# Two-layer trunk: SSD and gated delta mixers, adaptive modulation, gated MLPs

A Trainium2 kernel in raw Bass, and a series of changes to it. Each change is traced through the code, then its result is given.

The kernel is written with explicit engine queues and semaphores: SP loads weight blocks into the four-slot ring `raw`, and PE, ACT, DVE and Pool each run their own program. In the SSD mixer, `groups` runs eight groups on each of these four engines, each with three token chunks, where `u(c)` equals 3g + c. PE transposes the chunks into PSUM banks 0 to 2, builds the decay segments in bank 3 and the outputs in banks 4 to 6, while ACT copies and exponentiates, Pool forms weighted inputs, and DVE combines and gates. Between these steps PE also works off the remaining modulation weights: ten `ada_block` calls per group accumulate rows in bank 0, `ada_rows` copies them to `arow`, `ada_columns` transposes them back into bank 0, and `ada_bias` adds the bias into `ada`. The semaphores `ada_used`, `ada_row`, `ada_tr` and `ada_ready` order these four steps, and each wait carries a count computed from the group number.

## The inputs

The reference program's inputs, by name, type and shape:

~~~text
x_prompt: float32 [1, 128, 1024]
x_sample: float32 [1, 256, 1024]
state_ssd_fwd: float32 [1, 1, 32, 64, 128]
state_ssd_bwd: float32 [1, 1, 32, 64, 128]
state_gdn_fwd: float32 [1, 1, 16, 128, 128]
state_gdn_bwd: float32 [1, 1, 16, 128, 128]
c: float32 [1, 1024]
c_ctx: float32 [1024]
w_ada: float32 [2, 1024, 6144]
b_ada: float32 [2, 6144]
ln_g: float32 [2, 2, 1024]
ln_b: float32 [2, 2, 1024]
ssd_w_in: float32 [1, 1024, 6208]
ssd_conv_w: float32 [1, 3, 4096]
ssd_conv_b: float32 [1, 4096]
ssd_dt_bias: float32 [1, 2, 32]
ssd_a_log: float32 [1, 2, 32]
ssd_d: float32 [1, 32]
ssd_norm_w: float32 [1, 2048]
ssd_w_out: float32 [1, 2048, 1024]
gdn_w_in: float32 [1, 1024, 6208]
gdn_conv_w: float32 [1, 3, 4096]
gdn_dt_bias: float32 [1, 2, 16]
gdn_a_log: float32 [1, 2, 16]
gdn_norm_w: float32 [1, 128]
gdn_w_out: float32 [1, 2048, 1024]
ffn_w_up: float32 [2, 1024, 5632]
ffn_conv_w: float32 [2, 3, 3, 2816]
ffn_conv_b: float32 [2, 2816]
ffn_w_down: float32 [2, 2816, 1024]
~~~

## The kernel

This version passes the check below. Parts that the changes do not touch are left out, as marked.

~~~python
from contextlib import ExitStack
import concourse.bass as bass
from concourse import mybir
F32 = mybir.dt.float32
F32R = mybir.dt.float32r
BF16 = mybir.dt.bfloat16
ALU = mybir.AluOpType
ACT = mybir.ActivationFunctionType
AX_X = mybir.AxisListType.X
P = 128
DEPTH = 2
D = 1024
DT = D // P
TOK = 384
NCH = TOK // P
CTX, LAT1, LAT2 = range(NCH)
GRID_W = 64
GRID_H = 256 // GRID_W
N_IN = 49
CONV_T = 32
GATE_T = 16
N_OUT = 2 * DT
FF = 2816
FF_T = FF // P
N_DOWN = 2 * DT
KT_IN = DT
KT_DOWN = FF_T // 2
ADA_T = 6 * DT
ALPHA = 4.0 ** 0.25
LN_EPS = 1e-5
RMS_EPS = 1e-6
SSD_H, SSD_P, SSD_G = 32, 64, 8
GDN_H, GDN_KH = 16, 8
LEVELS = 7
RAW = 4
ADA_1 = 2 * DT
SPL = 2
VEC = {}
# ... lines 39 to 44 left out
NVEC = _at
MASKS = ("ident", "le", "ge", "gt", "lt", "ones")
class Idx:
    def __init__(self, base, i=None, step=0):
        self.base, self.i, self.step = base, i, step
    def __mul__(self, n):
        return Idx(self.base * n, self.i, self.step * n)
    def __add__(self, n):
        return Idx(self.base + n, self.i, self.step)
    @property
    def val(self):
        return self.base if self.i is None else self.i * self.step + self.base
    def mod(self, m):
        assert self.i is None or self.step % m == 0
        return self.base % m
    def div(self, m):
        assert self.i is None or self.step % m == 0
        return Idx(self.base // m, self.i, self.step // m)
# ... lines 63 to 72 left out
    def __init__(self, name, kind, n, kt, src, raw0, own0):
        self.name, self.kind, self.n, self.kt, self.src = name, kind, n, kt, src
        self.raw0, self.own0 = raw0, own0
def trunk(nc, io):
    ctx = ExitStack()
    with ctx:
        def sem(name):
            return ctx.enter_context(nc.semaphore(name))
        top = [(nc.sbuf_base + 31) // 32 * 32]
        WORD = {F32: 4, F32R: 4, BF16: 2}
        def nbytes(shape, dt):
            n = WORD[dt]
            for x in shape[1:]:
                n *= x
            return (n + 31) // 32 * 32
# ... lines 88 to 99 left out
        ZW = 2 * ADA_1 - 2
# ... lines 101 to 124 left out
        def mask(name):
            return masks[:, MASKS.index(name), :]
        def v(name):
            a, b = VEC[name]
            return vec[:, a:b]
# ... lines 130 to 132 left out
        ps = ctx.enter_context(nc.psum_tensor("ps", [P, 8, 512], F32))
        order, raw_n, own_n = [], 0, {"ada": 0, "split": 0}
        for name, kind, n, kt, src in (
                ("ada_first", "ada", ADA_1, KT_IN, io["w_ada"][0]),
                ("ssd_in", "split", N_IN, KT_IN, io["w_in"][0]),
                ("ada_rest0", "ada", ADA_T - ADA_1, KT_IN, io["w_ada"][0][ADA_1:ADA_T]),
                ("ada_rest1", "ada", ADA_T, KT_IN, io["w_ada"][1]),
                ("ssd_out", "split", N_OUT, KT_IN, io["w_out"][0]),
# ... lines 141 to 154 left out
        cond_zero, cond_silu = sem("cond_zero"), sem("cond_silu")
        ada_row, ada_tr = sem("ada_row"), sem("ada_tr")
        ada_ready = sem("ada_ready")
        h_mod, h_hi, h_lo = sem("h_mod"), sem("h_hi"), sem("h_lo")
        centre = sem("centre")
# ... lines 160 to 178 left out
        def used(b):
            for p in order:
                if p.raw0 <= b < p.raw0 + p.n:
                    return (ada_used if p.kind == "ada" else lo_ready), p.own0 + b - p.raw0
# ... lines 183 to 194 left out
        def split_hi(act, p, j):
            b, s = j + p.raw0, j + p.own0
            act.wait_ge(raw_in[b.mod(RAW)], ((b.div(RAW) + 1) * 16).val)
            act.wait_ge(blk_done, (s + 1).val)
            act.activation(whi[:, s.mod(SPL), 0:p.kt * P], raw[:, b.mod(RAW), 0:p.kt * P], ACT.Copy).then_inc(hi_ready, 1)
        def split_lo(pool, p):
            def one(j):
                b, s = j + p.raw0, j + p.own0
                pool.wait_ge(hi_ready, (s + 1).val)
                pool.tensor_tensor(wlo[:, s.mod(SPL), 0:p.kt * P], raw[:, b.mod(RAW), 0:p.kt * P],
                                   whi[:, s.mod(SPL), 0:p.kt * P].bitcast(F32), ALU.subtract).then_inc(lo_ready, 1)
            steps(pool, 0, p.n, one)
# ... lines 207 to 223 left out
        def tile_done(eng, p, t, q=1):
            eng.wait_ge(blk_done, ((t + 1) * q + (p.own0 + SPL)).val)
# ... lines 226 to 230 left out
                def both(s):
                    split(s + 2)
                    evacuate(s)
# ... lines 234 to 237 left out
        def busy(pe, bank, n):
            for k in range(n):
                pe.matmul(ps[:, bank, :], ident, masks[:, 1:5, :], start=True, stop=True)
        ada_flat = ada[:, :, :, :].rearrange("p l n c -> p (l n) c")
        arow = put("arow", [P, P], F32)
        def ada_block(pe, b, bank, k, n):
            pe.wait_ge(raw_in[b.mod(RAW)], ((b.div(RAW) + 1) * 16).val)
            for t in range(DT):
                mm = pe.matmul(ps[0:2 * n, bank, 0:P], scond[:, t, ZW - 2 * k:ZW - 2 * k + 2 * n],
                               raw[:, b.mod(RAW), t * P:(t + 1) * P],
                               start=(k == 0 and t == 0), stop=(k == n - 1 and t == DT - 1))
            mm.then_inc(ada_used, 1)
        def ada_columns(pe, n, bank):
            pe.matmul(ps[:, bank, 0:2 * n], arow[0:2 * n, :], ident[0:2 * n, 0:2 * n], start=True, stop=True).then_inc(ada_tr, 1)
        def ada_bias(dve, bank, first, n):
            return dve.tensor_tensor(ada_flat[:, bass.ds(first, n), :],
                                     ps[:, bank, 0:2 * n].rearrange("p (n c) -> p n c", c=2),
                                     v("b_ada")[:, bass.ds(first, n)].unsqueeze(2).to_broadcast([P, n, 2]), ALU.add)
        def ada_scale(dve, lay, part):
            w = ada[:, lay, part * DT:(part + 1) * DT, :]
            return dve.tensor_scalar(w, w, 1.0, None, ALU.add)
        def ada_first_pe(pe):
            pe.wait_ge(cond_silu, 1)
            for j in range(ADA_1):
                ada_block(pe, Idx(j), 5, j, ADA_1)
            pe.wait_ge(ada_row, 1)
            ada_columns(pe, ADA_1, 5)
        def ada_rows(act, bank, n):
            act.activation(arow[0:2 * n, :], ps[0:2 * n, bank, 0:P], ACT.Copy).then_inc(ada_row, 1)
        def ada_first_act(act):
            act.wait_ge(ada_used, ADA_1)
            ada_rows(act, 5, ADA_1)
        def ada_first_dve(dve):
            dve.wait_ge(ada_tr, 1)
            ada_bias(dve, 5, 0, ADA_1).then_inc(ada_ready, 1)
            dve.wait_ge(ada_ready, 1)
            ada_scale(dve, 0, 1).then_inc(ada_ready, 1)
        ADA_STEPS = 2 + SSD_G + 3
        SEQS = ((0, P, 0), (P, TOK, 1))
        def modulate_hi(act, m):
            lay, part = m // 2, 3 * (m % 2)
            act.wait_ge(ada_ready, ADA_STEPS if m else 2)
            for t in range(DT):
                act.wait_ge(ln_x, DT * (m - 1) + t + 1) if m else (act.wait_ge(x_in, 16) if t == 0 else None)
# ... lines 282 to 286 left out
        def modulate_lo(dve, m):
            lay, part = m // 2, 3 * (m % 2)
            dve.wait_ge(ada_ready, ADA_STEPS if m else 2)
            for t in range(DT):
                dve.wait_ge(ln_x, DT * (m - 1) + t + 1) if m else (dve.wait_ge(x_in, 16) if t == 0 else None)
# ... lines 292 to 299 left out
        def h_ready(pe, m):
            pe.wait_ge(h_hi, DT * (m + 1))
            pe.wait_ge(h_lo, DT * (m + 1))
# ... lines 303 to 340 left out
            def conv_centre(t):
                tile_done(act, p, t)
                act.wait_ge(conv_silu, (t + (32 * lay + 1)).val)
                act.activation(evac[:, t.mod(2), :], ps[:, t.mod(4), 0:TOK], ACT.Identity,
                               bias=cb[:, bass.ds(t.val, 1)], scale=cw[:, t.val, 1:2]).then_inc(centre, 1)
            def silu(t):
                act.wait_ge(conv_done, (t + (36 * lay + 4 + 1)).val)
                act.activation(proj[:, t.val, :], evac[:, t.mod(2), :], ACT.Silu).then_inc(conv_silu, 1)
            def conv_tile(t):
                conv_centre(t)
                silu(t + (-1))
            def gate_tile(t):
                tile_done(act, p, t)
                act.activation(proj[:, t.val, :], ps[:, t.mod(4), 0:TOK], ACT.Silu).then_inc(gate_done, 1)
            def first_gate(t):
                silu(t + (-1))
                gate_tile(t)
# ... lines 358 to 380 left out
        def back_pe(pe, name, n, rhi, rlo):
            p = phase[name]
            multiply(pe, p, 0, p.n, 2, rhi, rlo, gated, 10 * n, 2)
        def back_act(act, name, n):
            p, lay, part = phase[name], n // 2, 2 + 3 * (n % 2)
            def gate_out(j):
# ... lines 387 to 394 left out
                i.then_inc(gated, 1)
            act.wait_ge(ada_ready, ADA_STEPS)
            staggered(act, p, lambda j: split_hi(act, p, j), [(0, p.n, gate_out)])
        def back_dve(dve, n):
            def add(t):
                dve.wait_ge(gated, (t + (10 * n + 2 + 1)).val)
                dve.scalar_tensor_tensor(xr[:, t.val, :], xr[:, t.val, :], ALPHA, evac[:, t.mod(2), :],
                                         ALU.mult, ALU.add).then_inc(resid, 1)
            steps(dve, 0, DT, add)
        def up_pe(pe, lay):
            h_ready(pe, 2 * lay + 1)
            multiply(pe, phase[f"up{lay}"], 0, 2 * FF_T, 1, hhi, hlo, up_out, 48 * lay, 4)
# ... lines 407 to 416 left out
            def hidden_hi(t):
                act.wait_ge(up_out, (t * 2 + (48 * lay + 4 + 2)).val)
                act.activation(ghi[:, t.val, :], evac[:, t.mod(2) + 4, :], ACT.Copy).then_inc(g_hi, 1)
            def silu(j):
                t = j.div(2)
                act.wait_ge(up_out, (t * 2 + (48 * lay + 4 + 1)).val)
                act.activation(evac[:, t.mod(2) + 2, :], evac[:, t.mod(2), :], ACT.Silu).then_inc(f_silu, 1)
# ... lines 424 to 455 left out
            def hidden_lo(t):
                dve.wait_ge(g_hi, (t + (FF_T * lay + 2 + 1)).val)
                dve.tensor_tensor(glo[:, t.val, :], evac[:, t.mod(2) + 4, :], ghi[:, t.val, :].bitcast(F32),
                                  ALU.subtract).then_inc(g_lo, 1)
# ... lines 460 to 477 left out
        NH = (SSD_H, GDN_H)
        NB = tuple(6 * n for n in NH)
# ... lines 480 to 485 left out
        DT_CH = 9
# ... lines 487 to 501 left out
            def chain(ins):
                n[0] += 1
                ins.then_inc(dt_ch, 1)
                dve.wait_ge(dt_ch, n[0])
# ... lines 506 to 537 left out
            for k in range(2 if lay == 0 else 1):
                for c in range(NCH):
                    r = rows[0:64, (7, 1)[k] if lay == 0 else 1, c * P:(c + 1) * P]
                    mm = pe.transpose(ps[:, 1, (k * NCH + c) * 64:(k * NCH + c + 1) * 64], r, ident[0:64, 0:64])
            mm.then_inc(dt_tr, 1)
            pe.wait_ge(dt_tok, lay + 1)
            h = NH[lay]
            for c in range(NCH):
                a = tok_s[:, 1, c, :] if lay == 0 else tok_g[:, c, 0:32]
                o = ps[:, 6 + c // 2, (c % 2) * NB[lay]:(c % 2 + 1) * NB[lay]]
                for k, (m, lo, hi) in enumerate((("le", 0, h), ("ge", h, 2 * h), ("gt", 0, h), ("lt", h, 2 * h))):
                    pe.matmul(o[:, k * h:(k + 1) * h], mask(m), a[:, lo:hi], start=True, stop=True)
                mm = pe.matmul(o[:, 4 * h:6 * h], ones, a[:, 0:2 * h], start=True, stop=True)
            mm.then_inc(dt_cum, 1)
        st = [scratch0]
        def tmp(name, shape, dt=F32):
            t = put(name, shape, dt, at=st[0])
            st[0] += nbytes([P] + list(shape[1:]), dt)
            assert st[0] <= proj0, (name, st[0], proj0)
            return t
        stg = tmp("stg", [P, 2, 4, TOK])
        s0 = tmp("s0", [P, 2, 2, 256])
        xtok = tmp("xtok", [P, 2, NCH, TOK])
        seg_r = tmp("seg_r", [P, 2, 2, 512])
        e_s = tmp("e_s", [P, 2, 512])
        ge_s = tmp("ge_s", [P, 2, 2, 512])
        gm_s = tmp("gm_s", [P, NCH, 2, P])
        xw = tmp("xw", [P, 2, 4, 256])
        sdec = tmp("sdec", [P, 2, 2, 256])
        s1 = tmp("s1", [P, 2, 2, 256])
        xdt = tmp("xdt", [P, 2, 2, 256])
        inter = tmp("inter", [P, 512])
        ytok = tmp("ytok", [P, 2, 256])
        vtmp = tmp("vtmp", [P, 2, 2, P])
        st_sb = tmp("st_sb", [P, 2, 512])
        ADA_G = (2 * ADA_T - ADA_1) // SSD_G
        s_stg = [sem(f"s_stg{k}") for k in range(2)]
        s_out = [sem(f"s_out{k}") for k in range(2)]
        (s_a, s_xtok, s_gm, s_r, s_seg, s_exp, s_ge, s_xw, s_st, s_dec, s_new, s_stout, s_xdt, s_mm, s_yc, s_y,
         s_yt, s_vt, s_v) = (sem(x) for x in (
             "s_a", "s_xtok", "s_gm", "s_r", "s_seg", "s_exp", "s_ge", "s_xw", "s_st", "s_dec", "s_new", "s_stout",
             "s_xdt", "s_mm", "s_yc", "s_y", "s_yt", "s_vt", "s_v"))
        s_it = sem("s_it")
        def groups(eng, body):
            with eng.Fori(0, SSD_G // 2) as i:
                for b in range(2):
                    body(Idx(b, i, 2), lambda c, b=b, i=i: Idx(3 * b + c, i, 6), b)
        def tokens(c):
            return slice(c * P, (c + 1) * P)
        def heads(ap, n):
            return ap.unsqueeze(2).to_broadcast([P, 4, n])
        def h4(ap):
            return ap.rearrange("p (h n) -> p h n", h=4)
        def ssd_act(act):
            s0_in = io["s_ssd"]
            def stage(g, b):
                gg = (g if isinstance(g, int) else g.val) % SSD_G
                act.dma_start(stg[:, b, 0:2, :], proj[:, bass.ds(gg * 2, 2), :]).then_inc(s_stg[b], 16)
                act.dma_start(stg[:, b, 2, :], proj[:, gg + 16, :]).then_inc(s_stg[b], 16)
                act.dma_start(stg[:, b, 3, :], proj[:, gg + 24, :]).then_inc(s_stg[b], 16)
                act.dma_start(s0[:, b, :, :], s0_in[gg]).then_inc(s_stg[b], 16)
            act.wait_ge(conv_silu, 2 + CONV_T)
            act.wait_ge(blk_done, phase["ssd_in"].own0 + N_IN + SPL)
            act.wait_ge(dt_dec, 1)
            act.wait_ge(dt_last, 1)
            stage(0, 0)
            stage(1, 1)
            def group(g, u, b):
                act.wait_ge(s_stg[b], (g.div(2) * 64 + 64).val)
                for c in range(NCH):
                    act.wait_ge(s_a, (u(c) + 1).val)
                    act.wait_ge(s_xdt, (u(c) + 1).val)
                    act.wait_ge(s_st, (u(c) + 1).val)
                    act.activation(xtok[:, b, c, :], ps[:, c, 0:TOK], ACT.Copy).then_inc(s_xtok, 1)
                act.wait_ge(s_st, (u(0) + 7).val)
                act.wait_ge(s_out[b], (g.div(2) * 16 + 16).val)
                act.activation(st_sb[:, b, :], ps[:, 7, :], ACT.Copy).then_inc(s_stout, 1)
                for c in range(NCH):
                    act.wait_ge(s_seg, (u(c) + 3).val)
                    act.wait_ge(s_ge, (u(c) + 1).val)
                    act.activation(e_s[:, u(c).mod(2), :], ps[:, 3, :], ACT.Exp).then_inc(s_exp, 1)
                    if c == 0:
                        act.wait_ge(s_stout, (g + 1).val)
                        act.dma_start(io["o_ssd"][g.val], st_sb[:, b, :].rearrange("p (d n) -> p d n", d=2))\
                           .then_inc(s_out[b], 16)
                act.wait_ge(ada_used, (g * ADA_G + (ADA_1 + ADA_G)).val)
                act.wait_ge(ada_tr, (g + 1).val)
                ada_rows(act, 0, ADA_G)
                act.wait_ge(s_v, (u(2) + 3).val)
                stage(g + 2, b)
            groups(act, group)
            for b in range(2):
                act.wait_ge(s_stg[b], 64 * (SSD_G // 2 + 1))
                act.wait_ge(s_out[b], 16 * (SSD_G // 2 + 1))
        def ssd_pool(pool):
            pool.wait_ge(dt_last, 1)
            pool.wait_ge(blk_done, phase["ssd_in"].own0 + N_IN + SPL)
            def group(g, u, b):
                def dt_a(c, d):
                    return tok_s[:, 1, c, bass.ds((g * 4 + 32 * d).val, 4)]
                def segments(c):
                    pool.wait_ge(s_seg, (u(c) + 1).val)
                    m = ("le", "ge")
                    for d in range(2):
                        i = pool.tensor_tensor(h4(seg_r[:, u(c).mod(2), d, :]),
                                               mask(m[d]).unsqueeze(1).to_broadcast([P, 4, P]), heads(dt_a(c, d), P), ALU.mult)
                    i.then_inc(s_r, 1)
                def x_dt(c):
                    pool.wait_ge(s_xtok, (u(c) + 4).val)
                    pool.wait_ge(s_mm, (u(c) + 1).val)
                    for d in range(2):
                        i = pool.tensor_tensor(h4(xdt[:, u(c).mod(2), d, :]), h4(xtok[:, b, c, 0:256]),
                                               heads(tok_s[:, 0, c, bass.ds((g * 4 + 32 * d).val, 4)], SSD_P), ALU.mult)
                    i.then_inc(s_xdt, 1)
                def weighted(c, d, k):
                    return pool.tensor_tensor(h4(xw[:, b, k, :]), h4(xtok[:, b, c, 0:256]),
                                              heads(wdt[:, c, bass.ds((g * 4 + 32 * d).val, 4)], SSD_P), ALU.mult)
                segments(0)
                for c in range(NCH):
                    pool.wait_ge(s_xtok, (u(c) + 4).val)
                    pool.wait_ge(s_st, (u(c) + 1).val)
                    if c == CTX:
                        weighted(c, 0, 0)
                    i = weighted(c, (1, 0, 1)[c], c + 1)
                    i.then_inc(s_xw, 1)
                pool.wait_ge(s_stg[b], (g.div(2) * 64 + 64).val)
                for d in range(2):
                    pool.wait_ge(s_new, (g * 2 + (d + 1)).val)
                    pool.tensor_tensor(h4(sdec[:, b, d, :]), h4(s0[:, b, d, :]),
                                       heads(dec_s[:, 1 + d, bass.ds((g * 4 + (128 + 32 * d)).val, 4)], SSD_P),
                                       ALU.mult).then_inc(s_dec, 1)
                x_dt(0)
                segments(1)
                x_dt(1)
                segments(2)
                x_dt(2)
            groups(pool, group)
        def ssd_pe(pe):
            for s, n in ((s_seg, 2), (s_mm, 2), (s_st, 6), (s_yt, 2)):
                pe.sem_inc(s, n)
            def group(g, u, b):
                pe.wait_ge(s_stg[b], (g.div(2) * 64 + 64).val)
                for c in range(NCH):
                    pe.wait_ge(s_xtok, (u(c) + 1).val)
                    pe.wait_ge(s_gm, (u(c) + 1).val)
                    if c == 0:
                        pe.wait_ge(ada_ready, (g + 2).val)
                    for k in range(3):
                        pe.transpose(ps[:, c, k * P:(k + 1) * P], stg[:, b, k, tokens(c)], ident)
                    pe.matmul(ps[:, c, 3 * P:4 * P], stg[:, b, 2, tokens(c)], stg[:, b, 3, tokens(c)],
                              start=True, stop=True).then_inc(s_a, 1)
                def segment(c):
                    pe.wait_ge(s_exp, (u(c) + 1).val)
                    pe.wait_ge(s_r, (u(c) + 1).val)
                    r = seg_r[:, u(c).mod(2)]
                    pe.matmul(ps[:, 3, :], mask("gt"), r[:, 0, :], start=True, stop=False)
                    pe.matmul(ps[:, 3, :], mask("lt"), r[:, 1, :], start=False, stop=True).then_inc(s_seg, 1)
                def outputs(c):
                    y = 5 + u(c).mod(2)
                    pe.wait_ge(s_v, (u(c) + 1).val)
                    pe.wait_ge(s_yc, (u(c) + 1).val)
                    pe.wait_ge(s_ge, (u(c) + 3).val)
                    pe.wait_ge(s_xdt, (u(c) + 7).val)
                    if c != CTX:
                        pe.wait_ge(s_new, (g * 2 + 6).val)
                        f, w = (s0[:, b, 0, :], s1[:, b, 1, :]) if c == LAT1 else (s1[:, b, 0, :], s0[:, b, 1, :])
                        pe.matmul(ps[:, 4, 0:256], stg[:, b, 3, tokens(c)], f, start=True, stop=True)
                        pe.matmul(ps[:, 4, 256:512], stg[:, b, 3, tokens(c)], w, start=True, stop=True)
                    for h in range(4):
                        for d in range(2):
                            mm = pe.matmul(ps[:, y, h * SSD_P:(h + 1) * SSD_P], ge_s[:, u(c).mod(2), d, h * P:(h + 1) * P],
                                           xdt[:, u(c).mod(2), d, h * SSD_P:(h + 1) * SSD_P], start=(d == 0), stop=(d == 1))
                    mm.then_inc(s_mm, 1)
                def back(c):
                    pe.wait_ge(s_y, (u(c) + 1).val)
                    for k in range(2):
                        i = pe.transpose(ps[:, 5 + u(c).mod(2), 256 + k * P:256 + (k + 1) * P],
                                         ytok[:, u(c).mod(2), k * P:(k + 1) * P], ident)
                    i.then_inc(s_yt, 1)
                def ada_blocks(lo, hi):
                    if lo == 0:
                        pe.wait_ge(s_gm, (u(0) + 4).val)
                    for n in range(lo, hi):
                        ada_block(pe, Idx(ada0 + ADA_G * b + n, g.i, 2 * ADA_G), 0, n, ADA_G)
                ada0 = phase["ada_rest0"].raw0
                segment(0)
                ada_blocks(0, 4)
                for c in range(NCH):
                    pe.wait_ge(s_xw, (u(c) + 1).val)
                    if c == CTX:
                        pe.wait_ge(s_new, (g * 2 + 4).val)
                    if c == LAT1:
                        pe.wait_ge(s_stout, (g + 1).val)
                    for d, k in (((0, 0), (1, 1)), ((0, 2),), ((1, 3),))[c]:
                        mm = pe.matmul(ps[:, 7, d * 256:(d + 1) * 256], xtok[:, b, c, 256:384], xw[:, b, k, :],
                                       start=True, stop=True)
                    mm.then_inc(s_st, 1)
                ada_blocks(4, 6)
                segment(1)
                outputs(0)
                ada_blocks(6, 8)
                segment(2)
                ada_blocks(8, 10)
                outputs(1)
                back(0)
                outputs(2)
                pe.wait_ge(ada_row, (g + 2).val)
                ada_columns(pe, ADA_G, 0)
                back(1)
                back(2)
            groups(pe, group)
        def ssd_dve(dve):
            zg, dskip = gate, v("d_skip")
            def group(g, u, b):
                for c in range(NCH):
                    dve.wait_ge(s_xtok, (u(c) + 4).val)
                    for d, m in enumerate(("le", "ge")):
                        i = dve.tensor_tensor(gm_s[:, c, d, :], ps[:, c, 3 * P:4 * P], mask(m), ALU.mult)
                    i.then_inc(s_gm, 1)
                def decayed(c):
                    dve.wait_ge(s_exp, (u(c) + 2).val)
                    dve.wait_ge(s_mm, (u(c) + 1).val)
                    dve.wait_ge(s_gm, (u(c) + 4).val)
                    for d in range(2):
                        i = dve.tensor_tensor(h4(ge_s[:, u(c).mod(2), d, :]), h4(e_s[:, u(c).mod(2), :]),
                                              gm_s[:, c, d, :].unsqueeze(1).to_broadcast([P, 4, P]), ALU.mult)
                    i.then_inc(s_ge, 1)
                def combine(c):
                    k = u(c).mod(2)
                    dve.wait_ge(s_mm, (u(c) + 3).val)
                    dve.wait_ge(s_yt, (u(c) + 1).val)
                    y = ps[:, 5 + k, 0:256]
                    if c == CTX:
                        dve.tensor_copy(ytok[:, k, :], y).then_inc(s_y, 1)
                        dve.sem_inc(s_yc, 1)
                        return
                    dve.wait_ge(s_y, u(c).val)
                    for d in range(2):
                        i = dve.tensor_tensor(h4(inter[:, d * 256:(d + 1) * 256]), h4(ps[:, 4, d * 256:(d + 1) * 256]),
                                              heads(dec_s[:, c, bass.ds((g * 4 + 32 * d).val, 4)], SSD_P), ALU.mult)
                    i.then_inc(s_yc, 1)
                    dve.wait_ge(s_yc, (u(c) + 2).val)
                    dve.tensor_tensor(inter[:, 0:256], inter[:, 0:256], inter[:, 256:512], ALU.add).then_inc(s_it, 1)
                    dve.wait_ge(s_it, (g * 2 + c).val)
                    dve.tensor_tensor(ytok[:, k, :], y, inter[:, 0:256], ALU.add).then_inc(s_y, 1)
                def gated_out(c):
                    dve.wait_ge(s_yt, (u(c) + 3).val)
                    dve.wait_ge(s_v, (u(c) + 1).val)
                    for k in range(2):
                        i = dve.scalar_tensor_tensor(vtmp[:, u(c).mod(2), k, :], stg[:, b, k, tokens(c)], dskip[:, bass.ds((g * 2 + k).val, 1)],
                                                     ps[:, 5 + u(c).mod(2), 256 + k * P:256 + (k + 1) * P], ALU.mult, ALU.add)
                    i.then_inc(s_vt, 1)
                    dve.wait_ge(s_vt, (u(c) + 1).val)
                    z = zg[:, bass.ds((g * 2).val, 2), tokens(c)]
                    dve.tensor_tensor(z, z, vtmp[:, u(c).mod(2)], ALU.mult).then_inc(s_v, 1)
                dve.wait_ge(s_st, (u(2) + 7).val)
                for d in range(2):
                    dve.wait_ge(s_dec, (g * 2 + (d + 1)).val)
                    dve.tensor_tensor(s1[:, b, d, :], sdec[:, b, d, :], ps[:, 7, d * 256:(d + 1) * 256],
                                      ALU.add).then_inc(s_new, 1)
                decayed(0)
                decayed(1)
                combine(0)
                decayed(2)
                combine(1)
                gated_out(0)
                combine(2)
                dve.wait_ge(ada_tr, (g + 2).val)
                ada_bias(dve, 0, (g * ADA_G + ADA_1).val, ADA_G).then_inc(ada_ready, 1)
                gated_out(1)
                gated_out(2)
            dve.wait_ge(gate_done, 20)
            groups(dve, group)
            dve.wait_ge(ada_ready, 2 + SSD_G)
            for lay, part in ((0, 4), (1, 1), (1, 4)):
                ada_scale(dve, lay, part).then_inc(ada_ready, 1)
        def rms_act(act):
            std = small[:, 0:TOK]
            def square(t):
                act.wait_ge(rms_mm, (t + 1).val)
                act.activation(evac[:, t.mod(2) + 6, :], gate[:, t.val, :], ACT.Square).then_inc(rms_sq, 1)
            act.wait_ge(s_v, 2 + 3 * SSD_G)
            steps(act, 0, 16, square)
            act.wait_ge(rms_mm, 2 + 16)
            act.activation(std, ps[:, 7, 0:TOK], ACT.Sqrt, scale=1.0 / 2048, bias=eps[:, 1:2]).then_inc(rms_std, 1)
        def rms_pe(pe):
            pe.sem_inc(rms_mm, 2)
            for t in range(16):
                pe.wait_ge(rms_sq, t + 1)
                pe.matmul(ps[:, 7, 0:TOK], ones, evac[:, t % 2 + 6, :], start=(t == 0), stop=(t == 15)).then_inc(rms_mm, 1)
        def mixer_hi(act, lay):
            def one(t):
                if lay == 0:
                    act.wait_ge(y_scaled, (t + 1).val)
                act.activation(yhi[:, t.val, :], gate[:, t.val, :], ACT.Copy).then_inc(y_hi, 1)
            steps(act, 0, 16, one)
        def mixer_lo(dve, lay):
            rstd = small[:, TOK:2 * TOK]
            nw = v("ssd_norm")
            if lay == 0:
                dve.wait_ge(rms_std, 1)
                dve.reciprocal(rstd, small[:, 0:TOK]).then_inc(rms_rstd, 1)
                dve.wait_ge(rms_rstd, 1)
            def one(t):
                if lay == 0:
                    dve.scalar_tensor_tensor(gate[:, t.val, :], gate[:, t.val, :], nw[:, bass.ds(t.val, 1)], rstd,
                                             ALU.mult, ALU.mult).then_inc(y_scaled, 1)
            def two(t):
                dve.wait_ge(y_hi, (t + (16 * lay + 1)).val)
                dve.tensor_tensor(ylo[:, t.val, :], gate[:, t.val, :], yhi[:, t.val, :].bitcast(F32),
                                  ALU.subtract).then_inc(y_lo, 1)
            if lay == 0:
                steps(dve, 0, 16, one)
            steps(dve, 0, 16, two)
        def y_ready(pe, lay):
            pe.wait_ge(y_hi, 16 * (lay + 1))
            pe.wait_ge(y_lo, 16 * (lay + 1))
        l_sq, l_mm, l_std, l_inv, l_done = (sem(x) for x in ("l_sq", "l_mm", "l_std", "l_inv", "l_done"))
        def l2_act(act):
            def square(t):
                act.wait_ge(l_mm, (t + 1).val)
                act.activation(evac[:, t.mod(2) + 6, :], proj[:, t.val, :], ACT.Square).then_inc(l_sq, 1)
            def root(scale, bias):
                def f(t):
                    act.wait_ge(l_mm, (t + 3).val)
                    act.wait_ge(l_inv, (t + 1).val)
                    act.activation(evac[:, t.mod(2) + 4, :], ps[:, 4 + t.mod(2), 0:TOK], ACT.Sqrt, scale=scale,
                                   bias=bias).then_inc(l_std, 1)
                return f
            q_root, k_root = root(float(P), eps[:, 2:3]), root(1.0, eps[:, 1:2])
            act.wait_ge(conv_silu, 2 + 2 * CONV_T)
            square(Idx(0))
            for lo, hi, f in ((0, 8, q_root), (8, 15, k_root)):
                def both(t, f=f):
                    square(t + 1)
                    f(t)
                steps(act, lo, hi, both)
            k_root(Idx(15))
        def l2_pe(pe):
            pe.sem_inc(l_mm, 2)
            def one(t):
                pe.wait_ge(l_sq, (t + 1).val)
                pe.wait_ge(l_std, (t + 1).val)
                pe.matmul(ps[:, 4 + t.mod(2), 0:TOK], ones, evac[:, t.mod(2) + 6, :], start=True, stop=True).then_inc(l_mm, 1)
            steps(pe, 0, 16, one)
        def l2_dve(dve):
            def one(t):
                dve.wait_ge(l_std, (t + 3).val)
                dve.wait_ge(l_done, (t + 1).val)
                dve.reciprocal(evac[:, t.mod(2) + 2, :], evac[:, t.mod(2) + 4, :]).then_inc(l_inv, 1)
                dve.wait_ge(l_inv, (t + 3).val)
                dve.tensor_tensor(proj[:, t.val, :], proj[:, t.val, :], evac[:, t.mod(2) + 2, :], ALU.mult).then_inc(l_done, 1)
            steps(dve, 0, 16, one)
        st[0] = scratch0
        stq = tmp("stq", [P, 4, TOK])
        U = tmp("U", [P, NCH, 8, P])
        T_at = st[0]
        T = tmp("T", [P, NCH, 8, P])
        N_at = st[0]
        N = tmp("N", [P, NCH, 8, P])
        O_at = st[0]
        Noff = tmp("Noff", [P, NCH, 8, P])
        V_at = st[0]
        V = tmp("V", [P, NCH, 8, P])
        qk = tmp("qk", [P, NCH, 2, 512])
        vtok = tmp("vtok", [P, NCH, 512])
        vtok_at = st[0] - nbytes([P, NCH, 512], F32)
        stv = put("stv", [P, 4, TOK], F32, at=O_at)
        gr = put("gr", [P, 2, 512], F32, at=V_at)
        ge = put("ge", [P, 512], F32, at=V_at + 4096)
        gke = put("gke", [P, 512], F32, at=V_at + 6144)
        gkq = put("gkq", [P, 2, 256], F32, at=V_at + 8192)
        rhs = put("rhs", [P, 4, 512], F32, at=T_at)
        ktok = put("ktok", [P, NCH, 256], F32, at=T_at + 8192)
        bv = put("bv", [P, 6, 512], F32, at=N_at)
        vn = put("vn", [P, 6, 512], F32, at=O_at)
        S0 = put("S0", [P, 2, 512], F32, at=V_at)
        S1 = put("S1", [P, 2, 512], F32, at=V_at + 4096)
        vd = put("vd", [P, 2, 512], F32, at=V_at + 8192)
        ot = put("ot", [P, 3, 512], F32, at=vtok_at)
        (g_r, g_kkq, g_kk, g_seg, g_e, g_et, g_vt, g_vtok, g_ke, g_n, g_qk, g_off, g_w1, g_u0, g_t0, g_rst, g_v1, g_ut,
         g_u, g_t, g_bv, g_kt, g_ktok, g_tr, g_ks, g_rr, g_vn, g_vd, g_st, g_sd, g_s1, g_so, g_om, g_ss, g_rs, g_on,
         g_yt, g_v, g_c, g_sum, g_sq, g_stg, g_s0, g_sout, lev_in, lev_ready) = (sem(x) for x in (
             "g_r g_kkq g_kk g_seg g_e g_et g_vt g_vtok g_ke g_n g_qk g_off g_w1 g_u0 g_t0 g_rst g_v1 g_ut g_u g_t g_bv "
             "g_kt g_ktok g_tr g_ks g_rr g_vn g_vd g_st g_sd g_s1 g_so g_om g_ss g_rs g_on g_yt g_v g_c g_sum g_sq g_stg g_s0 "
             "g_sout lev_in lev_ready").split())
        lev32 = put("lev32", [P, 2, LEVELS, P], F32, at=top_evac)
        HG = GDN_H // 4
        TASKS = ((CTX, 0), (CTX, 1), (LAT1, 0), (LAT2, 1), (LAT2, 0), (LAT1, 1))
        SLOT = (2, 3, 0, 1, 0, 1)
        def turns(eng, body):
            with eng.Fori(0, HG) as i:
                body(i, lambda k, n: Idx(k, i, n))
        class Chain:
            def __init__(self, eng, s, i, per_turn):
                self.eng, self.s, self.i, self.per, self.n = eng, s, i, per_turn, 0
            def __call__(self, ins):
                self.n += 1
                ins.then_inc(self.s, 1)
                self.eng.wait_ge(self.s, self.i * self.per + self.n)
            def end(self):
                assert self.n == self.per, self.n
        def heads4(ap, n=P):
            return ap.unsqueeze(2).to_broadcast([P, 4, n])
        def col(t, c, first, d, i):
            return t[:, c, bass.ds(i * 4 + (first + GDN_H * d), 4)]
        def half(ap, l, odd):
            return ap.rearrange("p n (b t s) -> p n b t s", t=2, s=1 << l)[:, :, :, odd, :]
        def half1(ap, l, odd):
            return ap.rearrange("p (b t s) -> p b t s", t=2, s=1 << l)[:, :, odd, :]
        def packed(ap, l):
            return ap.rearrange("p (n b s) -> p n b s", n=4, s=1 << l)
        def gdn_act(act):
            act.wait_ge(dt_last, 2)
            act.wait_ge(l_done, 2 + 16)
            act.wait_ge(gate_done, 40)
            def turn(i, at):
# ... lines 955 to 984 left out
                def solved(q):
                    act.wait_ge(g_tr, at(q + 1, 6).val)
                    act.activation(vn[:, q, :], ps[:, (0, 1, 4, 5, 4, 5)[q], :], ACT.Copy).then_inc(g_vn, 1)
                def state_out(q):
                    act.wait_ge(g_st, at(q + 1, 4).val)
                    act.activation(rhs[:, SLOT[q], :], ps[:, 6 + q, :], ACT.Copy).then_inc(g_so, 1)
# ... lines 991 to 1013 left out
                def off(l, c):
                    for d in range(2):
                        a = pool.tensor_tensor(Noff[:, c, 4 * d:4 * d + 4, :], N[:, c, 4 * d:4 * d + 4, :],
                                               level[:, d, l, :].unsqueeze(1).to_broadcast([P, 4, P]), ALU.mult)
                    a.then_inc(g_off, 1)
# ... lines 1019 to 1047 left out
        def gdn_pe(pe):
            for s, n in ((g_seg, 1), (g_et, 1)):
                pe.sem_inc(s, n)
            def turn(i, at):
# ... lines 1052 to 1125 left out
                def state_add(q):
# ... lines 1127 to 1131 left out
                    mm.then_inc(g_st, 1)
                def outputs(c):
                    b = (0, 1, 4)[c]
                    if c != CTX:
                        pe.wait_ge(g_s1, at(2, 2).val)
                        f, w = (S0[:, 0], S1[:, 1]) if c == LAT1 else (S1[:, 0], S0[:, 1])
                        for k in range(2):
                            for bank, s in ((b + 1, f), (b + 2, w)):
                                pe.matmul(ps[:, bank, k * 256:(k + 1) * 256], stq[:, 2 + k, tokens(c)],
                                          s[:, k * 256:(k + 1) * 256], start=True, stop=True)
                    for h in range(4):
                        for d in range(2):
                            q = TASKS.index((c, d))
                            mm = pe.matmul(ps[:, b, h * P:(h + 1) * P], qk[:, c, d, h * P:(h + 1) * P],
                                           vn[:, q, h * P:(h + 1) * P], start=(d == 0), stop=(d == 1))
                    mm.then_inc(g_om, 1)
                def back(c):
                    pe.wait_ge(g_on, at(c + 1, 3).val)
                    pe.wait_ge(g_v, at(c + 1, 3).val)
                    for h in range(4):
                        mm = pe.transpose(ps[:, 7, h * P:(h + 1) * P], ot[:, 2, h * P:(h + 1) * P], ident)
                    mm.then_inc(g_yt, 1)
# ... lines 1154 to 1166 left out
                for q in (2, 3):
                    pe.wait_ge(g_so, at(q - 1, 2).val)
                    state_add(q)
                outputs(CTX)
                for q in (4, 5):
                    pe.wait_ge(g_s1, at(TASKS[q][1] + 1, 2).val)
# ... lines 1173 to 1178 left out
                pe.wait_ge(g_vn, at(7, 6).val)
                outputs(LAT1)
                outputs(LAT2)
                back(LAT1)
                back(LAT2)
# ... lines 1184 to 1188 left out
                def kpair(t):
                    return ps[:, 6, :].rearrange("p (k t n) -> p k t n", k=2, t=2)[:, :, t, :]
# ... lines 1191 to 1274 left out
                def normed(c):
                    dve.wait_ge(g_rs, at(c + 1, 3).val)
                    if c:
                        dve.wait_ge(g_yt, at(c, 3).val)
                    dve.tensor_tensor(h4(ot[:, 2, :]), h4(ot[:, 0, :]), heads4(ss[:, c, 2, :]), ALU.mult).then_inc(g_on, 1)
                def gated_out(c):
                    dve.wait_ge(g_yt, at(c + 1, 3).val)
                    z = gate[:, bass.ds(i * 4, 4), tokens(c)]
                    dve.scalar_tensor_tensor(z, h4(ps[:, 7, :]), nw[:, 0:1], z, ALU.mult, ALU.mult).then_inc(g_v, 1)
# ... lines 1284 to 1326 left out
        def _(act):
            act.sem_inc(g_hi, 2)
            for s, n in ((s_xtok, 3), (s_exp, 1), (conv_silu, 2), (f_silu, 2), (l_std, 2), (g_e, 1), (g_vn, 1),
                         (g_sout, 16)):
                act.sem_inc(s, n)
# ... lines 1332 to 1406 left out
    def cols(a):
        a = a.reshape(a.shape[:-1] + (-1, P))
        return np.moveaxis(a, -1, 0)
    def blocks(w, kt, q):
        w = np.pad(w, ((0, 0), (0, -w.shape[1] % P)))
        m = w.shape[1] // P
        w = w.reshape(q, kt, P, m, P)
        return np.ascontiguousarray(w.transpose(3, 0, 2, 1, 4)).reshape(m * q, P, kt * P)
    vec = np.zeros((P, NVEC), np.float32)
    def fill(name, a):
        lo, hi = VEC[name]
        a = a.reshape(a.shape[0], -1)
        vec[:a.shape[0], lo:hi] = a
# ... lines 1420 to 1468 left out
def kernel(**inputs):
# ... lines 1470 to 1474 left out
    for name, a in layouts(inputs).items():
        arrays[name + "_in"] = a
        dram[name] = nc.dram_tensor(name + "_in", a.shape, F32, kind="ExternalInput").ap()
    for k in ("w_ada", "w_in", "w_out", "w_up", "w_down"):
        dram[k] = [dram.pop(k + "0"), dram.pop(k + "1")]
    for name, shape in (("y", (P, DT, TOK)), ("o_ssd", (SSD_G, P, 2, 256)), ("o_gdn", (4, P, 2, 512))):
        dram[name] = nc.dram_tensor(name + "_out", shape, F32, kind="ExternalOutput").ap()
# ... lines 1482 to 1489 left out
~~~

## The check

Each version is built for the chip and then run in the instruction-level simulator with its race detector on. The run must end, and the outputs must be finite and agree with the reference within bounds. A version can fail by a data race (a PSUM bank conflict among them), a semaphore race, a deadlock, NaN or inf, wrong values, a read of memory that it has not written, or a refusal by the build. The simulator fills memory that was never written with NaN and refuses most reads of bytes that still belong to an earlier tile.

## Change 1, to the kernel above

~~~diff
--- before.py
+++ after.py
@@ -680,8 +680,6 @@
                 for c in range(NCH):
                     pe.wait_ge(s_xtok, (u(c) + 1).val)
                     pe.wait_ge(s_gm, (u(c) + 1).val)
-                    if c == 0:
-                        pe.wait_ge(ada_ready, (g + 2).val)
                     for k in range(3):
                         pe.transpose(ps[:, c, k * P:(k + 1) * P], stg[:, b, k, tokens(c)], ident)
                     pe.matmul(ps[:, c, 3 * P:4 * P], stg[:, b, 2, tokens(c)], stg[:, b, 3, tokens(c)],
@@ -720,8 +718,9 @@
                     for n in range(lo, hi):
                         ada_block(pe, Idx(ada0 + ADA_G * b + n, g.i, 2 * ADA_G), 0, n, ADA_G)
                 ada0 = phase["ada_rest0"].raw0
+                pe.wait_ge(ada_ready, (g + 2).val)
                 segment(0)
-                ada_blocks(0, 4)
+                ada_blocks(0, 3)
                 for c in range(NCH):
                     pe.wait_ge(s_xw, (u(c) + 1).val)
                     if c == CTX:
@@ -732,19 +731,21 @@
                         mm = pe.matmul(ps[:, 7, d * 256:(d + 1) * 256], xtok[:, b, c, 256:384], xw[:, b, k, :],
                                        start=True, stop=True)
                     mm.then_inc(s_st, 1)
-                ada_blocks(4, 6)
+                ada_blocks(3, 5)
                 segment(1)
                 outputs(0)
+                ada_blocks(5, 6)
+                segment(2)
+                outputs(1)
                 ada_blocks(6, 8)
-                segment(2)
-                ada_blocks(8, 10)
-                outputs(1)
                 back(0)
                 outputs(2)
-                pe.wait_ge(ada_row, (g + 2).val)
-                ada_columns(pe, ADA_G, 0)
+                ada_blocks(8, 10)
                 back(1)
                 back(2)
+                pe.wait_ge(ada_row, (g + 2).val)
+                pe.wait_ge(s_exp, (u(2) + 2).val)
+                ada_columns(pe, ADA_G, 3)
             groups(pe, group)
         def ssd_dve(dve):
             zg, dskip = gate, v("d_skip")
@@ -802,10 +803,10 @@
                 combine(1)
                 gated_out(0)
                 combine(2)
-                dve.wait_ge(ada_tr, (g + 2).val)
-                ada_bias(dve, 0, (g * ADA_G + ADA_1).val, ADA_G).then_inc(ada_ready, 1)
                 gated_out(1)
                 gated_out(2)
+                dve.wait_ge(ada_tr, (g + 2).val)
+                ada_bias(dve, 3, (g * ADA_G + ADA_1).val, ADA_G).then_inc(ada_ready, 1)
             dve.wait_ge(gate_done, 20)
             groups(dve, group)
             dve.wait_ge(ada_ready, 2 + SSD_G)
~~~

The change respaces the `ada_blocks` calls, moves `ada_columns` and `ada_bias` to the group's end and to bank 3, and moves the `ada_ready` wait to `segment(0)`. Two things are to be checked: whether bank 3 is untouched by `segment` and the `e_s` activation from `ada_columns` until `ada_bias` has read it, and whether `ada_rows` has read bank 0 before the next group's transposes.

`segment` writes bank 3 three times per group, and ACT reads it into `e_s`, adding one to `s_exp` each time. `s_exp` starts at 1, so the group's third read brings it to 3g + 4, which is `u(2) + 2`. PE waits for that count before `ada_columns(pe, ADA_G, 3)`. `ada_bias` waits for `ada_tr` at g + 2, reads bank 3 and raises `ada_ready` to g + 3. The next group's `segment(0)` waits for exactly g + 3, so no segment overwrites the columns early.

In bank 0, the calls cover 3 + 2 + 1 + 2 + 2 = 10 blocks in ascending order, and `ada_used` reaches the 10g + 26 that ACT awaits. `ada_rows` then reads bank 0 and raises `ada_row` to g + 2. PE waits for that before `ada_columns`, so the next group's transposes follow the read. `ada_bias` no longer touches bank 0, so these transposes need no `ada_ready`.

The moved `ada_bias` follows `gated_out(2)`, which needs `back(2)`; PE issues that before `ada_columns`. No wait depends on later work.

Verdict: it passes the check.

Result: the version passed the check.

## Change 2, to the kernel above

~~~diff
--- before.py
+++ after.py
@@ -802,10 +802,10 @@
                 combine(1)
                 gated_out(0)
                 combine(2)
-                dve.wait_ge(ada_tr, (g + 2).val)
-                ada_bias(dve, 0, (g * ADA_G + ADA_1).val, ADA_G).then_inc(ada_ready, 1)
                 gated_out(1)
                 gated_out(2)
+                dve.wait_ge(ada_tr, (g + 2).val)
+                ada_bias(dve, 3, (g * ADA_G + ADA_1).val, ADA_G).then_inc(ada_ready, 1)
             dve.wait_ge(gate_done, 20)
             groups(dve, group)
             dve.wait_ge(ada_ready, 2 + SSD_G)
~~~

The change moves the `ada_tr` wait and `ada_bias` in `ssd_dve` behind the last two `gated_out` calls and has `ada_bias` read bank 3 instead of bank 0. Two things are to be checked: whether `ada_bias` reads the bank that `ada_columns` wrote for the same group, and whether `gated_out(1)` and `gated_out(2)` can finish without the `ada_ready` increment that now follows them.

`ssd_pe` still calls `ada_columns(pe, ADA_G, 0)`, which writes `ps[:, 0, 0:20]` and raises `ada_tr` to g + 2. `ada_bias(dve, 3, ...)` waits for that count but reads `ps[:, 3, 0:20]`. The last writer of bank 3 in the group is `segment(2)`. `decayed(2)` waited for `s_exp` at `u(2) + 2`, so that segment is complete, and the next group's `segment(0)` comes after the `ada_ready` wait at `c == 0`. The read is ordered, but its bytes are segment sums of the SSD decay, not modulation columns.

`gated_out(1)` and `gated_out(2)` need `s_yt` from `back(1)` and `back(2)`. In PE these follow the `ada_row` wait and `ada_columns`, and none of them waits for this group's `ada_ready`. The first wait for g + 3 is in the next group, so every count arrives.

The eight groups store segment sums plus `b_ada` into columns `10g + 16` to `10g + 25`, that is 16 to 95 of `ada_flat`: layer 0 from part 2 on and all of layer 1. Every later modulation uses wrong values, while the columns of `ada_first_dve`, on which the SSD state rests, stay right.

Verdict: it gives wrong values.

Result: the version gave wrong values.

~~~text
output 0 (1, 128, 1024): relative error 1.414e+00 (under 2e-2 is asked for); farthest at (0, 19, 140): -0.08486992120742798 for -7.605996131896973
output 1 (1, 256, 1024): relative error 1.414e+00 (under 2e-2 is asked for); farthest at (0, 105, 895): -2.8152153491973877 for 6.08008337020874
output 2 (1, 1, 32, 64, 128): relative error 2.846e-06 (under 2e-2 is asked for); farthest at (0, 0, 9, 45, 32): 1.2310495376586914 for 1.2310367822647095
output 3 (1, 1, 32, 64, 128): relative error 4.060e-06 (under 2e-2 is asked for); farthest at (0, 0, 20, 50, 61): 9.527023315429688 for 9.526968002319336
output 4 (1, 1, 16, 128, 128): relative error 6.362e+00 (under 2e-2 is asked for); farthest at (0, 0, 8, 89, 17): 46.94459915161133 for -0.03244710713624954
[cut]
~~~

## Change 3, to the kernel above

~~~diff
--- before.py
+++ after.py
@@ -680,8 +680,6 @@
                 for c in range(NCH):
                     pe.wait_ge(s_xtok, (u(c) + 1).val)
                     pe.wait_ge(s_gm, (u(c) + 1).val)
-                    if c == 0:
-                        pe.wait_ge(ada_ready, (g + 2).val)
                     for k in range(3):
                         pe.transpose(ps[:, c, k * P:(k + 1) * P], stg[:, b, k, tokens(c)], ident)
                     pe.matmul(ps[:, c, 3 * P:4 * P], stg[:, b, 2, tokens(c)], stg[:, b, 3, tokens(c)],
@@ -720,8 +718,9 @@
                     for n in range(lo, hi):
                         ada_block(pe, Idx(ada0 + ADA_G * b + n, g.i, 2 * ADA_G), 0, n, ADA_G)
                 ada0 = phase["ada_rest0"].raw0
+                pe.wait_ge(ada_ready, (g + 2).val)
                 segment(0)
-                ada_blocks(0, 4)
+                ada_blocks(0, 3)
                 for c in range(NCH):
                     pe.wait_ge(s_xw, (u(c) + 1).val)
                     if c == CTX:
~~~

The change moves the `ada_ready` wait in `ssd_pe` from before the first transposes to before `segment(0)`, and shortens `ada_blocks(0, 4)` to `ada_blocks(0, 3)`. Two things are to be checked: whether `ada_bias` has read bank 0 before the next group's transposes write it, and whether the `ada_blocks` calls of a group still issue all `ADA_G` blocks that `ada_used` must count.

`ada_columns` still writes bank 0, and `ada_bias(dve, 0, ...)` still reads it. The next group's first transpose writes `ps[:, 0, 0:128]`. The remaining waits in front of it are `s_stg`, `s_xtok` and `s_gm`. The first two count staging transfers and ACT copies, and DVE's `s_gm` increments stand at the head of a group, before that group's `ada_bias`. Nothing now orders the bias read before the overwrite; the wait before `segment(0)` comes after the transposes. That is a race on bank 0, which needs group 1 to begin.

A group now issues blocks 0 to 2, 4 and 5, 6 and 7, 8 and 9: nine of the `ADA_G` = 10. `ada_used` goes from 16 to 25 in group 0, and `ssd_act` asks for 26 before `ada_rows(act, 0, ADA_G)`.

ACT therefore adds no more to `ada_row`, which stands at 1 from `ada_first_act`. PE needs 2 at `pe.wait_ge(ada_row, (g + 2).val)`, and the next `ada_block` is behind that wait in group 1. ACT and PE wait for each other in group 0, before the race can occur.

Verdict: it deadlocks.

Result: the version deadlocked.

~~~text
DeadlockException: Deadlock detected!
simulate(): machine quiescent with 17 timeline(s) still parked — deadlock:
  Core 0: ACT waits for PE, PE waits for ACT.
  The program has branches, so an instruction said to be still to come may never run.
  Core 0: ACT is stuck at I-1951 (EventSemaphore, just before kernel.py:266): ada_used (Sem106) is 25 and must be >= 26. PE I-4252 (Matmult, kernel.py:246) adds 1 on each pass of its loop, and PE is stuck in that loop at I-4408; 17 more instructions would add to it.
  Core 0: PE is stuck at I-4408 (Matmult, kernel.py:251): ada_row (Sem112) is 1 and must be >= 2. ACT I-1952 (Activation, kernel.py:266) would add 1, but comes 1 instruction after I-1951, where ACT is stuck; 1 more instruction would add to it.
[cut]
~~~

## Change 4, on top of change 1

~~~diff
--- before.py
+++ after.py
@@ -680,6 +680,8 @@
                 for c in range(NCH):
                     pe.wait_ge(s_xtok, (u(c) + 1).val)
                     pe.wait_ge(s_gm, (u(c) + 1).val)
+                    if c == 0:
+                        pe.wait_ge(ada_ready, (g + 2).val)
                     for k in range(3):
                         pe.transpose(ps[:, c, k * P:(k + 1) * P], stg[:, b, k, tokens(c)], ident)
                     pe.matmul(ps[:, c, 3 * P:4 * P], stg[:, b, 2, tokens(c)], stg[:, b, 3, tokens(c)],
~~~

The change puts a wait on `ada_ready` back before the first transposes of each group in `ssd_pe`, while the same wait before `segment(0)` stays. Two things are to be checked: whether `ada_ready` can reach `g + 2` without any work that follows those transposes, and whether bank 3 is still held for `ada_bias` until `segment(0)` of the next group writes it.

`ada_first_dve` adds two to `ada_ready`, and each group's `ada_bias` adds one. Group 0 asks for 2, which is there. Group g asks for g + 2, the count left by `ada_bias` of group g - 1. That `ada_bias` needs `ada_tr` at g + 1 from `ada_columns`, and the two `gated_out` calls ahead of it need `back(1)` and `back(2)`; PE has issued all three before group g begins. `ada_columns` needed `ada_row` at g + 1, which ACT gives after the ten blocks 3 + 2 + 1 + 2 + 2 of group g - 1 bring `ada_used` to 10(g - 1) + 26. No step in this chain uses the transposes behind the new wait.

`ada_columns(pe, ADA_G, 3)` writes bank 3 after `s_exp` has reached `u(2) + 2`, when ACT has read all three segments. The next writer of bank 3 is `segment(0)` of the following group, since the transposes go to banks 0 to 2. The kept wait there has the same threshold g + 2, already met at the transposes, so `ada_bias` has read bank 3 before `segment(0)` writes it.

Verdict: it passes the check.

Result: the version passed the check.
